# A change to a kernel

A Trainium2 kernel in raw Bass. Each change is traced through the code before it is run; then its result is given, and at the end why.

## The inputs

From the reference program:

~~~python
D_MODEL = 1024
BATCH = 1
SEQ = 512
DEPTH = 1
HEAD_DIM = 64
NSA_HEADS = 8
NSA_KV_GROUPS = 2
SWA_HEADS = 8
SWA_KV_GROUPS = 2
FOX_HEADS = 8
MIX_WIDTH = 8 * HEAD_DIM
N_BRANCH = 3
Q_BLOCK = 128
CMP_LEN = 32
CMP_STRIDE = 16
CMP_HIDDEN = 256
SLC_LEN = 64
SLC_TOPK = 8
NSA_WINDOW = 256
SWA_WINDOW = 128
N_BUCKETS = 32
MAX_DISTANCE = 128
D_FF = 256 * ((8 * D_MODEL // 3 + 255) // 256)
CONV_WIDTH = 3
RMS_EPS = 1e-6
NEG_INF = -1e30
FORCE_SCORE = 1e9
N_QK_GAINS = 6
KV_A = NSA_KV_GROUPS * HEAD_DIM
KV_B = SWA_KV_GROUPS * HEAD_DIM
IN_SPLITS = (
    ('a_q', NSA_HEADS * HEAD_DIM), ('a_kc', KV_A), ('a_vc', KV_A), ('a_ks', KV_A), ('a_vs', KV_A),
    ('a_kw', KV_A), ('a_vw', KV_A), ('a_gate', NSA_HEADS * 3),
    ('b_q', SWA_HEADS * HEAD_DIM), ('b_k', KV_B), ('b_v', KV_B),
    ('c_q', FOX_HEADS * HEAD_DIM), ('c_k', FOX_HEADS * HEAD_DIM), ('c_v', FOX_HEADS * HEAD_DIM),
    ('c_f', FOX_HEADS),
    ('merge', N_BRANCH * D_MODEL),
)
DEPTH_2 = 2
def setup_inputs(seed=0):
    out = dict(first_inputs(seed))
    for name, value in second_inputs(seed + 1).items():
        if name != "x":
            out[name + "_2"] = value
    return out
def setup_inputs(seed=0):
    import zlib
    import numpy as np
    out = dict(_drawn_inputs(seed))
    spreads = {}
    factors = {'qk_gain': 2.922,
     'sinks': 7.727,
     'conv_b': 3.78,
     'b_ada_2': 2.752,
     'q_scale_2': 8.0,
     'k_scale_2': 8.0,
     'sgu_ln_g_2': 25.069,
     'sgu_ln_b_2': 25.059,
     'b_spatial_2': 25.528,
     'w_branch_a_2': 3.224}
    for name, (base, spread) in spreads.items():
        noise = np.random.default_rng([zlib.crc32(name.encode()), seed]).standard_normal(out[name].shape)
        drawn = base * np.exp(spread * noise) if base else spread * noise
        out[name] = jnp.asarray(drawn.astype(out[name].dtype))
    for name, factor in factors.items():
        out[name] = (out[name] * factor).astype(out[name].dtype)
    return out
~~~

## The kernel

This version passes the check below. Parts that the changes do not touch are left out, as marked.

~~~python
from contextlib import ExitStack
import numpy as np
import concourse.bass as bass
from concourse import mybir
F32 = mybir.dt.float32
R32 = mybir.dt.float32r
ACT = mybir.ActivationFunctionType
ALU = mybir.AluOpType
AX = mybir.AxisListType
P = 128
T = 512
TT = T // P
D = 1024
DK = D // P
# ... lines 15 to 21 left out
N_CMP = 31
CMP_HID = 256
L_TAB = 384
LAYERS = 2
# ... lines 26 to 29 left out
SHIFT1, SCALE1, GATE1, SHIFT2, SCALE2, GATE2 = [i * DK for i in range(6)]
# ... lines 31 to 34 left out
AT_ONES = 2 * MAX_NORMED - 2
# ... lines 36 to 41 left out
def shape_constants():
# ... lines 43 to 45 left out
    block = ((p // HD) == (c // HD)).astype(np.float32)
# ... lines 47 to 77 left out
    before = (np.arange(P)[:, None] < np.arange(P)[None, :]).astype(np.float32)
# ... lines 79 to 87 left out
    for first in (0, 32):
# ... lines 89 to 97 left out
def vectors_by_partition(given):
# ... lines 99 to 106 left out
    first = [twice(given["qk_gain"][0]), turned(given["norm_mix"][0]), turned(given["norm_ffn"][0])]
# ... lines 108 to 117 left out
class Chain:
    def __init__(self, sem, eng):
        self.sem, self.n, self.eng = sem, 0, eng
    def __call__(self, ins):
        ins.then_inc(self.sem, 1)
        self.n += 1
# ... lines 124 to 177 stand in the diff
        self.issued = 0
        total = [0] * self.slots
        self.need = []
        for c, parts in enumerate(chunks):
            total[c % self.slots] += 16 * len(parts)
            self.need.append(total[c % self.slots])
    def slot(self, c, k, n, at=0):
        return self.mem[:, c % self.slots, at:at + k * n].rearrange("p (k n) -> p k n", k=k)
    def run_ahead(self, sp, end):
        for c in range(self.issued, min(end + self.slots, len(self.chunks))):
            if c >= self.slots:
                sp.wait_ge(self.used, c - self.slots + 1)
            for at, k, n, part, src in self.chunks[c]:
                sp.dma_start(self.slot(c, k, n, at)[part], src).then_inc(self.loaded[c % self.slots], 16)
# ... lines 192 to 200 stand in the diff
    def __init__(self, prog, ctx, ring, pieces):
        self.ring, self.pieces = ring, pieces
        self.hi = prog.sb(ctx, "pieces_hi", [P, self.BUFFERS, 4, P], R32)
        self.lo = prog.sb(ctx, "pieces_lo", [P, self.BUFFERS, 4, P], R32)
# ... lines 205 to 213 left out
    def rest(self, dve, s, i):
# ... lines 215 to 218 left out
        if leaves:
            dve.wait_ge(s["lo_ready"], i + 1)
            dve.sem_inc(self.ring.used, 1)
# ... lines 222 to 229 left out
class Modulation:
    def __init__(self, prog, ctx, cond, first, end, buffers):
        self.buffers = buffers
        self.prog, self.cond, self.first, self.end = prog, cond, first, end
        self.views = [rows(prog.dram["w_ada_2"][j // ADA])[:, :, j % ADA * 512:(j % ADA + 1) * 512] for j in range(first, end)]
# ... lines 235 to 243 stand in the diff
        while 4 * self.n_loads < self.all_rows and 4 * (self.n_loads - self.buffers + 1) <= done:
            i = self.n_loads
            if i >= self.buffers:
                act.wait_ge(self.row, 4 * (i - self.buffers + 1))
            part = i % 2 * 4
            act.dma_start(self.mem[:, i % self.buffers, :, :],
                          self.views[i // 2][:, part:part + 4, :]).then_inc(self.loaded[i % self.buffers], 16)
            self.n_loads += 1
    def add_rows(self, dve, n):
        for r in range(self.n_rows, min(self.n_rows + n, self.all_rows)):
            j, k, i = r // DK, r % DK, r // 4
            if r % 4 == 0:
                dve.wait_ge(self.loaded[i % self.buffers], 16 * (i // self.buffers + 1))
            if k == 0 and j >= 2:
                dve.wait_ge(self.summed, j - 1)
            if k > 0:
                dve.wait_ge(self.row, r)
            w, acc, c = self.mem[:, i % self.buffers, r % 4, :], self.acc[:, j % 2, :], self.cond[:, k:k + 1]
            if k == 0:
                dve.tensor_scalar(acc, w, c, None, ALU.mult).then_inc(self.row, 1)
            else:
                dve.scalar_tensor_tensor(out=acc, in0=w, scalar=c, in1=acc, op0=ALU.mult, op1=ALU.add).then_inc(self.row, 1)
        self.n_rows = min(self.n_rows + n, self.all_rows)
    def sum_columns(self, pe, done):
        while self.n_sums < min(done, self.all_rows) // DK:
            j = self.n_sums
            pe.wait_ge(self.row, DK * (j + 1))
# ... lines 271 to 273 left out
            last.then_inc(self.summed, 1)
            self.n_sums += 1
    def finish(self, prog, mod, small):
        cols = slice(4 * self.first, 4 * self.end)
        with prog.stage("biased") as (block, s):
            @block.tensor
            def _(pe):
                self.sum_columns(pe, self.all_rows)
            @block.vector
            def _(dve):
                dve.wait_ge(self.summed, self.end - self.first)
                dve.tensor_tensor(mod[:, cols], self.bank[:, :], small[:, cols], ALU.add).then_inc(s["biased"], 1)
                if self.end == ADA * LAYERS:
                    dve.wait_ge(s["biased"], 1)
                    for l in range(LAYERS):
# ... lines 289 to 299 stand in the diff
    return w.rearrange("(k p) n -> p k n", p=P)
ALL, LEFT, RIGHT = slice(0, P), slice(0, HD), slice(HD, P)
class Heads:
    def __init__(self, tiles, normed, turned):
# ... lines 304 to 307 left out
        for n, (j, x, gain) in enumerate(normed):
            self.at_square.setdefault(2 * j + 3, []).append(n)
            self.at_sum.setdefault(2 * j + 4, []).append(n)
# ... lines 311 to 317 left out
def project_heads(prog, ring, tiles, h, end, normed, turned, tables=(), forget=None, sinks=None):
# ... lines 319 to 321 left out
    with ExitStack() as ctx:
# ... lines 323 to 341 left out
        with side as (block, s):
            @block.sync
            def _(sp):
                for table in made:
                    table.load(sp, s)
                if forget:
                    forget.load(sp, s)
                if sinks is not None:
                    sp.dma_start(sinks[:, 0, :], d["sinks"].to_broadcast([P, H])).then_inc(s["sinks_loaded"], 16)
                first = tiles[0][0]
                for i, table in enumerate(made):
                    ring.run_ahead(sp, first + i + 1)
                    table.write(sp, s)
                ring.run_ahead(sp, end)
            if forget:
                @block.gpsimd
                def _(pool):
                    forget.clear_rows(pool, s)
            @block.tensor
            def _(pe):
                def wait_emptied(j):
                    pe.wait_ge(s["emptied_dve"] if j % 2 == 0 else s["emptied_act"], j // 2 + 1)
                def sum_squares(n):
                    pe.wait_ge(s["squared"], n + 1)
                    first = AT_ONES - 2 * n
# ... lines 367 to 401 left out
            def _(act):
# ... lines 403 to 407 left out
                def square(n):
                    j, x, gain = normed[n]
# ... lines 410 to 479 left out
    def __init__(self, prog, ctx, line, tables, group, reach, order):
        self.prog, self.tables, self.group, self.order = prog, tables, group, order
        self.width = tables.shape[2]
        self.first = 1 + (H + 2) * order
        self.tab = prog.sb(ctx, f"tab_{order}", [33, H])
        self.hot = prog.sb(ctx, f"hot_{order}", [33, L_TAB])
        self.line = line
# ... lines 487 to 528 left out
    def __init__(self, prog, ctx, f, left, right):
        self.prog, self.f, self.left, self.right = prog, f, left, right
        self.fb = prog.sb(ctx, "fb", [H, 1])
        self.work = prog.sb(ctx, "work", [H, 3, T])
        self.minus = prog.sb(ctx, "minus", [P, T])
# ... lines 534 to 554 left out
        work, left, right, minus, prog = self.work, self.left, self.right, self.minus, self.prog
# ... lines 556 to 582 left out
def attention(prog, units, oT, loads=()):
# ... lines 584 to 587 left out
        summed = prog.ps(ctx, "summed", [P, 2, T])
# ... lines 589 to 600 left out
                def _(sp):
                    for dst, view in loads:
                        sp.dma_start(dst, view).then_inc(s["side_loaded"], 16)
                    sp.wait_ge(s["side_loaded"], 16 * len(loads))
# ... lines 605 to 699 left out
                        dve.tensor_scalar(probs, probs, a, x["factor"], ALU.mult, ALU.mult).then_inc(s["scaled"], 1)
# ... lines 701 to 715 left out
    return dict(q=q, k=k, n=n, v=v, tile=tile, opens=opens, closes=closes, bias=bias, extra=extra, sink=sink,
                minus_sink=minus_sink, factor=factor, first=first, last=last)
# ... lines 718 to 737 left out
    for which in range(2):
# ... lines 739 to 751 left out
    for part in range(2):
# ... lines 753 to 758 left out
def opening(prog, ring, params, x_tok, square, gather, xT, x_loaded, gain, heads_gains, query_scales, cond, h):
    nc, d = prog.nc, prog.dram
    hi, lo = h
    with ExitStack() as ctx:
# ... lines 763 to 768 left out
        with prog.stage(*[f"x_loaded_{t}" for t in range(TT)], "params_loaded", "square_loaded", "gather_loaded", "filled",
# ... lines 770 to 772 left out
            def _(sp):
                sp.dma_start(params[:, :], d["vectors"]).then_inc(s["params_loaded"], 16)
                for t in range(TT):
                    sp.dma_start(x_tok[:, t, :], d["x"][0, t * P:(t + 1) * P, :]).then_inc(s[f"x_loaded_{t}"], 16)
                sp.dma_start(square[:, :], d["cst_square"]).then_inc(s["square_loaded"], 16)
                sp.dma_start(gather[:, :], d["cst_norm"][:, 0:AT_SELECT]).then_inc(s["gather_loaded"], 16)
                sp.dma_start(select[:, :], d["cst_norm"][0:N_ROWS, AT_SELECT:NORM_W]).then_inc(s["gather_loaded"], 16)
                ring.run_ahead(sp, 0)
                sp.dma_start(xT[:, :, :], d["x_turned"]).then_inc(x_loaded, 16)
                sp.wait_ge(s["gather_loaded"], 32)
            @block.gpsimd
            def _(pool):
                pool.memset(prog.eps[:, :], RMS_EPS).then_inc(s["filled"], 1)
                pool.memset(prog.ones[:, :], 1.0)
                pool.memset(prog.ln_eps[:, :], LN_EPS)
                pool.memset(prog.zeros[:, :], 0.0)
                pool.wait_ge(s["gather_loaded"], 32)
                pool.tensor_copy(prog.select[:, :], select[:, :])
            @block.tensor
            def _(pe):
                pe.wait_ge(s["square_loaded"], 16)
                for m in range(DK):
                    side = m // 4
                    pe.wait_ge(s["scaled_dve"], 2 * side + 2)
                    pe.wait_ge(s["scaled_act"], 2 * side + 2)
                    for t in range(TT):
                        last = pe.transpose(banks[:, m, t * P:(t + 1) * P], x_hat[:, t, m * P:(m + 1) * P], prog.ident[:, :])
                    last.then_inc(s["turned"], 1)
            @block.scalar
            def _(act):
# ... lines 803 to 817 left out
                for m in range(DK):
                    act.wait_ge(s["turned"], m + 1)
                    act.activation(hi[:, m, :], banks[:, m, :], ACT.Copy, scale=gain[:, m:m + 1]).then_inc(s["hi_ready"], 1)
            @block.vector
            def _(dve):
# ... lines 823 to 834 left out
                for m in range(DK):
                    dve.wait_ge(s["hi_ready"], m + 1)
                    dve.scalar_tensor_tensor(out=lo[:, m, :], in0=banks[:, m, :], scalar=gain[:, m:m + 1],
                                             in1=hi[:, m, :].bitcast(F32), op0=ALU.mult, op1=ALU.subtract)
def first_block(prog, xT, mod, params, square):
    nc, d = prog.nc, prog.dram
# ... lines 841 to 844 left out
    with ExitStack() as ctx:
# ... lines 846 to 852 stand in the diff
        conv_w = small[:, at_taps:at_taps + 3 * FT].rearrange("p (i f) -> p i f", i=3)
# ... lines 854 to 856 left out
        with ExitStack() as mixers:
            oT = prog.sb(mixers, "oT", [P, 3, 4, T])
            heads = mixers.enter_context(ExitStack())
# ... lines 860 to 871 left out
            heads.close()
            with ExitStack() as merged:
# ... lines 874 to 876 left out
                residual_product(prog, ring, at["w_out"], y, xT, ada=ada, x_loaded=x_loaded,
                                 norm=(oT[:, 2, 0:3, :], norm_ffn, ffn_sums, *h))
                ada.finish(prog, mod, ada_small)
        with ExitStack() as ffn:
            spread = prog.sb(ffn, "spread", [P, T])
            ada = Modulation(prog, ffn, cond, ADA_MERGE, ADA * LAYERS, 3)
# ... lines 883 to 893 stand in the diff
    return [(chunk, w[:, :, start + i * P:start + (i + 1) * P], [(ALL, WHOLE, dst[:, i, :])])
            for i in range(dst.shape[1])]
def twin_tiles(ring, chunk, stride, start, dst, shifted=False):
    w = ring.slot(chunk, DK, stride)
    parts = []
    for g in range(2):
        parts.append((half(g), WHOLE, dst[LEFT, g, :]))
        if shifted:
            parts.append((half(g), slice(1, T), dst[RIGHT, g, 0:T - 1]))
        else:
            parts.append((half(g), WHOLE, dst[RIGHT, g, :]))
    return [(chunk, w[:, :, start:start + P], parts)]
def mixer_a(prog, ring, at, h, oT, gains, pos, tables_b):
    nc, d = prog.nc, prog.dram
    with ExitStack() as ctx:
# ... lines 909 to 935 left out
        for m in range(H // 2):
            for t in range(TT):
                tile = (m, slice(t * P, (t + 1) * P))
                for branch in range(3):
                    for h in (2 * m, 2 * m + 1):
# ... lines 941 to 957 left out
                        else:
                            n = 7 + 8 * t
                            first = 415 - P * t
                            units.append(unit(query, kcT[side, g, 0:n], n, [(n, vc[0:n, g, :])], tile,
                                              bias=tables[:, h, first:first + 16 * (n - 1) + 1:16],
                                              factor=factors[:, h:h + 1] if t == 0 else gate, **ends))
        attention(prog, units, oT[:, 0, :, :])
def compress(prog, ring, at, cT, kcT, vc, pos, gain, tables, near, w_tok, factors):
    nc, d = prog.nc, prog.dram
    with ExitStack() as ctx:
        w2 = prog.sb(ctx, "w2", [P, 2, 2, HD])
        window = prog.sb(ctx, "window", [P, 2, 16, 2 * N_CMP])
        hid = prog.sb(ctx, "hid", [P, 2, 2, 2 * N_CMP])
# ... lines 971 to 981 left out
        with prog.stage("loaded", "window_ready", "hidden_ready", "gelu_made", "hidden_turned", "gelu_ready", "keys_made", "out_ready", "keys_ready",
                        "squared", "summed", "root_ready", "rstd_ready", "spread_ready") as (block, s):
            @block.sync
            def _(sp):
                for which in range(2):
                    sp.dma_start(w2[:, which, :, :], rows(d["cmp_w2"][0, which], 2)).then_inc(s["loaded"], 16)
                ring.run_ahead(sp, at["cmp_w1"] + 2)
            @block.tensor
            def _(pe):
# ... lines 991 to 1018 left out
                first = AT_ONES
# ... lines 1020 to 1132 left out
def merge_branches(prog, ring, c0, h, oT, y, n_branch, ada=None):
# ... lines 1134 to 1155 left out
            def _(sp):
                ring.run_ahead(sp, c0 + n)
# ... lines 1158 to 1248 left out
def residual_product(prog, ring, c0, y, xT, factor=None, ada=None, x_loaded=None, norm=None):
# ... lines 1250 to 1262 left out
            def _(sp):
                ring.run_ahead(sp, c0 + 2)
            if norm:
                @block.gpsimd
                def _(pool):
                    pool.wait_ge(s["squared"], 1)
                    for m in range(1, DK - 1):
                        pool.wait_ge(s["squared"], m + 1)
                        if m >= 2:
                            pool.wait_ge(s["gathered"], m - 1)
                        pool.tensor_tensor(squares[:, 2, :], squares[:, 2, :], squares[:, m % 2, :],
                                           ALU.add).then_inc(s["gathered"], 1)
# ... lines 1275 to 1376 left out
                def _(sp):
                    ring.run_ahead(sp, c0 + (FH + 1) // 2)
                @block.gpsimd
                def _(pool):
                    if opens:
                        pool.wait_ge(s["spread_ready"], 1)
                    for m in range(FH):
                        pool.wait_ge(s["gelu_ready"], m + 1)
                        pool.tensor_tensor(taps[:, m % 2, :], taps[:, m % 2, :], spread[:, :],
                                           ALU.mult).then_inc(s["scaled"], 1)
# ... lines 1387 to 1497 left out
            banks = prog.ps(down, "down", [P, 4, T])
# ... lines 1499 to 1508 left out
                def _(sp):
                    ring.run_ahead(sp, c1 + DK // 2)
                @block.tensor
                def _(pe):
                    for m in range(DK):
                        if m >= 4:
                            pe.wait_ge(s["added"], m - 3)
                        for j, k in enumerate(starts):
                            split.product(pe, s, n * m + j, banks[:, m % 4, :], hid_hi, hid_lo, k, j == 0, j == n - 1)
                        ada.sum_columns(pe, ada_down + ADA_D * (m - 1))
                @block.scalar
                def _(act):
                    for i in range(n * DK):
                        if i % n == 0:
                            ada.load(act, ada_down + ADA_D * (i // n - 1))
                        split.round(act, s, i)
                @block.vector
                def _(dve):
                    def add(m):
                        dve.wait_ge(s["piece_used"], n * (m + 1))
                        dve.tensor_tensor(xT[:, m, :], banks[:, m % 4, :], xT[:, m, :], ALU.add).then_inc(s["added"], 1)
                    for m in range(DK):
                        for j in range(n):
                            split.rest(dve, s, n * m + j)
                        if m >= 1:
                            add(m - 1)
                        ada.add_rows(dve, ADA_D)
                    add(DK - 1)
# ... lines 1537 to 1540 left out
EXPERTS, TOP, GROUPS, TOP_GROUPS = 64, 8, 8, 4
FF = 256
# ... lines 1543 to 1574 left out
class Experts:
    WHOLE, FIRST, SECOND = range(3)
    def __init__(self, prog, ctx, l):
# ... lines 1578 to 1585 stand in the diff
        return self.mem[:, slot, 0:4 * DK * P].rearrange("p (h k n) -> p h k n", h=2, k=DK)
    def down(self, slot):
# ... lines 1588 to 1593 left out
    def load_up(self, sp, slot, e):
        for m in range(2):
            at = 2 * m * DK * P
            sp.dma_start(self.mem[:, slot, at:at + 2 * DK * P],
                         self.routed[m][self.l, e].rearrange("(p k) n -> p (k n)", p=P)).then_inc(self.up_loaded[slot], 16)
# ... lines 1599 to 1607 stand in the diff
        self.halves = (LEFT, RIGHT)
        self.seats = prog.sb(ctx, "seats", [P, 2, TT, P], R32)
        self.picked = prog.sb(ctx, "picked", [P, TT, 2, 4], R32)
# ... lines 1611 to 1617 stand in the diff
        if b == 1:
            for i, e in enumerate(es):
                dve.tensor_copy(self.picked[:, :, i:i + 1, :], info[:, :, bass.ds(e, 1), :])
        for t in range(TT):
            for i, e in enumerate(es):
                part = self.parts(b)[i]
                last = dve.tensor_scalar(self.seats[:, b, t, part], prog.count[:, 0:part.stop - part.start], firsts[i],
# ... lines 1625 to 1636 left out
    def keep_reads(self, dve, b, out):
        for i, part in enumerate(self.parts(b)):
            last = dve.tensor_scalar(self.read_at[part, b:b + 1], out[part, 4 * i:4 * i + 1], float(T), None, ALU.add)
        return last
    def keep_notes(self, dve, b, j, out):
        for i, part in enumerate(self.parts(b)):
            last = dve.tensor_copy(self.note[part, bass.ds(j, 1), :].rearrange("p a n -> p (a n)"),
                                   out[part, 4 * i + 1:4 * i + 4])
        return last
    def gather(self, prog, pool, b, last_token):
        return pool.indirect_dma_start(self.x[:, b, :], None, prog.dram["tokens"],
# ... lines 1648 to 1656 stand in the diff
    n_rows = N_ROWS
    with ExitStack() as ctx:
# ... lines 1659 to 1690 left out
        with prog.stage(*Split.SEMS, "gather_loaded", "select_ready", "rope_loaded", "tables", "affine_loaded", "h_made", "h_rounded", "h_split", "emptied_dve",
# ... lines 1692 to 1695 left out
            def _(sp):
                ring.run_ahead(sp, 0)
                sp.dma_start(prog.gather[:, :], d["cst_norm"][:, 0:AT_SELECT]).then_inc(s["gather_loaded"], 16)
                sp.dma_start(select[:, :], d["cst_norm"][0:N_ROWS, AT_SELECT:SELECT_2]).then_inc(s["gather_loaded"], 16)
                sp.dma_start(rope[:, :], d["cst_rope"]).then_inc(s["rope_loaded"], 16)
                for i, name in enumerate(("sgu_ln_g_2", "sgu_ln_b_2")):
                    sp.dma_start(affine[:, i, :], d[name][l:l + 1, :].to_broadcast([P, SGU])).then_inc(s["affine_loaded"], 16)
                for dst, src in tables:
                    sp.dma_start(dst, src).then_inc(s["tables"], 16)
                ring.run_ahead(sp, u + 1)
                if tables:
                    sp.wait_ge(s["tables"], 16 * len(tables))
            @block.gpsimd
            def _(pool):
                pool.memset(prog.zeros[:, :], 0.0)
                pool.wait_ge(s["gather_loaded"], 32)
                pool.tensor_copy(prog.select[:, :], select[:, :]).then_inc(s["select_ready"], 1)
            @block.tensor
            def _(pe):
                def sum_squares(n):
                    pe.wait_ge(s["squared"], n + 1)
                    first = AT_ONES - 2 * n
# ... lines 1718 to 1924 left out
            def _(pe):
                for m in range(4):
                    for g in (2 * m, 2 * m + 1):
                        ps = half(g)
                        for t in range(TT):
                            last = pe.matmul(banks[ps, m, t * P:(t + 1) * P], v[:, t, g * HD:(g + 1) * HD],
                                             w_sT[:, g, :], start=True, stop=True)
                    last.then_inc(s["mixed_ready"], 1)
            @block.vector
            def _(dve):
                link = Chain(s["step"], dve)
                for m in range(4):
                    dve.wait_ge(s["mixed_ready"], m + 1)
                    for_each = b_wide[:, m:m + 1, :].to_broadcast([P, TT, P])
                    link(dve.tensor_tensor(work[:, m % 2, :].rearrange("p (t i) -> p t i", t=TT),
                                           banks[:, m, :].rearrange("p (t i) -> p t i", t=TT), for_each, ALU.add))
                    link(dve.tensor_tensor(oT[:, m, :], oT[:, m, :], work[:, m % 2, :], ALU.mult))
def route_tokens(prog, experts, passes, late_norms, mod, xT, rw, rb, shared_down, shared_down_loaded,
                 hid, sel, seat, info, plan, base):
    nc, d = prog.nc, prog.dram
    gain, shift = late_norms[:, 0, :], late_norms[:, 1, :]
    with ExitStack() as ctx:
# ... lines 1947 to 1976 left out
        before, index = prog.before, prog.index
# ... lines 1978 to 1985 left out
        with prog.stage("shared_loaded", "folded", "rows_turned", "stats_ready", "moments_ready", "root_ready", "rstd_ready",
                        "offset_ready", "normalised_act", "normalised_dve", "early", "back_made", "x_made", "h_made", "made", "made_copied", "made_turned", "scored", "step", "h_turned",
                        "h_copied", "stored", "gate_made", "up_made", "silu_ready", "chosen", "counted", "cols_ready",
                        "plan_turned", "plan_ready", "cleared", "matched", "found", "noted",
                        "read_noted", "go") as (block, s):
            find_ps = [banks[:, 1 + b, 0:8] for b in range(2)]
            def experts_of(eng, b):
                return [eng.value_load(plan[0:1, at:at + 1], min_val=0, max_val=EXPERTS - 1)
                        for at in ((0,) if b == 0 else (P, P + 1))]
            @block.gpsimd
            def _(pool):
                pool.memset(passes.x[:, :, :], 0.0).then_inc(s["cleared"], 1)
                last_token = pool.to_reg(T - 1)
                pool.wait_ge(s["cleared"], 1)
                pool.wait_ge(s["stored"], 16)
                for b in range(2):
                    pool.wait_ge(s["read_noted"], b + 1)
                    pool.sem_inc(s["go"], 1)
                    passes.gather(prog, pool, b, last_token).then_inc(passes.gathered[b], 16)
            @block.sync
            def _(sp):
                for j in range(2):
                    sp.dma_start(shared_up[:, j, :, :], rows(experts.shared[j])).then_inc(s["shared_loaded"], 16)
                sp.dma_start(shared_down[:, :, :], rows(experts.shared[2], 2)).then_inc(shared_down_loaded, 16)
                sp.wait_ge(s["h_copied"], 2 * TT)
                sp.dma_start(d["tokens"].rearrange("(t p) n -> p t n", p=P), h_tok[:, :, :]).then_inc(s["stored"], 16)
                sp.wait_ge(s["plan_ready"], 1)
                experts.first_loads(sp, plan)
                sp.wait_ge(s["stored"], 16)
# ... lines 2015 to 2121 left out
            def _(dve):
# ... lines 2123 to 2256 left out
                for i, (own, other) in enumerate((((1, 0), (0, 0)), ((0, 1), (1, 1)))):
                    first = firsts[:, 1 - i:2 - i]
# ... lines 2259 to 2282 left out
                for b in range(2):
                    dve.wait_ge(s["found"], b + 1)
                    passes.keep_reads(dve, b, find_ps[b]).then_inc(s["read_noted"], 1)
                    passes.keep_notes(dve, b, b, find_ps[b]).then_inc(s["noted"], 1)
                shared_hidden(0)
                shared_hidden(1)
def routed_experts(prog, experts, passes, seat, info, plan, base):
    nc, d = prog.nc, prog.dram
    with ExitStack() as ctx:
        note, x, gathered, halves = passes.note, passes.x, passes.gathered, passes.halves
        share = prog.sb(ctx, "share", [P, P])
        write_at = ctx.enter_context(nc.sbuf_tensor(f"write_at_{prog.stages}", [P, 2], mybir.dt.uint32))
        xT = prog.sb(ctx, "x_turned", [P, 2, DK, P])
        gated = prog.sb(ctx, "gated", [P, 2, FF])
        hid = prog.sb(ctx, "hid_seats", [P, 2, FF])
# ... lines 2298 to 2301 left out
        up_ps = prog.ps(ctx, "up_ps", [P, 2, T])
        hid_ps = prog.ps(ctx, "hid_ps", [P, T])
# ... lines 2304 to 2312 stand in the diff
            def end_of(eng):
                return eng.value_load(plan[0:1, 2 * P:2 * P + 1], min_val=15, max_val=31)
            def past(j, n):
                return not isinstance(j, int) or j >= n
            def all_waited(eng, sems, n):
                for sem in sems:
                    eng.wait_ge(sem, n)
# ... lines 2320 to 2357 left out
                    pool.sem_inc(s["go"], 1)
# ... lines 2359 to 2364 left out
                    pool.sem_inc(s["go"], 1)
# ... lines 2366 to 2389 left out
            def _(pe):
# ... lines 2391 to 2407 left out
                def up(r, b):
# ... lines 2409 to 2429 left out
                def down(r, b):
# ... lines 2431 to 2530 left out
            def _(dve):
# ... lines 2532 to 2561 left out
                def weigh(r, b):
# ... lines 2563 to 2571 left out
                    dve.wait_ge(s["shared_out"], j + 1)
                    dve.tensor_scalar(y[:, b, 0:512], y_ps[:, 0, :], share[:, bass.ds(j, 1)], None,
                                      ALU.mult).then_inc(s["y_dve"], 1)
                for sem in (s["matched"], s["read_noted"], s["noted"]):
                    dve.sem_inc(sem, 2)
# ... lines 2577 to 2602 left out
                with dve.Fori(2, last) as r:
                    both(r)
# ... lines 2605 to 2611 stand in the diff
    with ExitStack() as ctx:
        rows_sb = prog.sb(ctx, "rows_sb", [P, 2 * TT, half_r, D])
# ... lines 2614 to 2618 left out
        if out is not None:
# ... lines 2620 to 2622 left out
        with prog.stage(*[f"loaded_{j}" for j in range(2 * TT)], "halved", "paired", "turned", "updated", "rows_made",
# ... lines 2624 to 2631 left out
            def _(sp):
                for j in range(2 * TT):
                    t, part = j // 2, j % 2
                    sp.dma_start(rows_sb[:, j, :, :],
                                 results[t, :, part * half_r:(part + 1) * half_r, :]).then_inc(s[f"loaded_{j}"], 16)
                    if out is not None and j == 1:
                        for i in range(2):
                            sp.dma_start(norm_rows[:, i, :], rows_of_norm[i].to_broadcast([P, D])).then_inc(
# ... lines 2640 to 2699 left out
            def _(act):
                for t in range(TT):
# ... lines 2702 to 2711 left out
                    if out is None:
                        for m in range(DK if t < TT - 1 else 4):
                            if m % 4 == 0:
                                act.wait_ge(s["backed"], 2 * t + m // 4 + 1)
                            act.activation(xT[:, m, tile(t)], banks[:, 6 + m // 4, (m % 4) * P:(m % 4 + 1) * P],
                                           ACT.Identity, bias=shift[:, m:m + 1],
                                           scale=gain[:, m:m + 1]).then_inc(s["applied"], 1)
            def finish_rows(eng, t, scaled, finished, n):
                eng.wait_ge(s["normalised"], 2 * t + 2)
                eng.tensor_tensor(done_rows[:, t, :], rows_hat[:, t % 2, :], norm_rows[:, 0, :],
                                  ALU.mult).then_inc(s[scaled], 1)
# ... lines 2723 to 2731 stand in the diff
            @block.vector
            def _(dve):
# ... lines 2734 to 2740 left out
                def update(t):
                    for m in range(DK):
                        if m % 4 == 0:
                            dve.wait_ge(s["turned"], DK * (2 * t + 1) + m + 4)
                        dve.scalar_tensor_tensor(out=xT[:, m, tile(t)], in0=sums(t, m), scalar=factor[:, m:m + 1],
                                                 in1=xT[:, m, tile(t)], op0=ALU.mult, op1=ALU.add).then_inc(s["updated"], 1)
# ... lines 2747 to 2779 left out
def second_block(prog, xT, all_mod, late, out):
    nc, d = prog.nc, prog.dram
    with ExitStack() as ctx:
# ... lines 2783 to 2785 left out
        prog.before, prog.count, prog.index, prog.limits, prog.steps, prog.behind, prog.absent, prog.turns = [
            lists[:, sum(LISTS[0:i]):sum(LISTS[0:i + 1])] for i in range(len(LISTS))]
# ... lines 2788 to 2791 left out
        for l in range(LAYERS):
            mod = all_mod[:, 6 * DK * l:6 * DK * (l + 1)]
            small = late[:, 32 + l * SMALL:32 + (l + 1) * SMALL]
            norms = small[:, 0:4 * DK].rearrange("p (i k) -> p i k", i=4)
            qk = small[:, 4 * DK:4 * DK + 2]
            with ExitStack() as mixer:
# ... lines 2798 to 2801 left out
                with ExitStack() as heads:
# ... lines 2803 to 2810 left out
                    token_inputs(prog, ring, at, l, xT, mod, h, qk, tables if l == 0 else [], qT, kT, v_tok,
# ... lines 2812 to 2815 left out
                                   [(w_sT[:, :, :], d["gating_weights"][l]), (b_wide[:, :, :], d["gating_shifts"][l])])
                    spatial_gating(prog, w_sT, b_wide, v, oT[:, 1, :, :])
# ... lines 2818 to 2831 stand in the diff
                info = prog.sb(moe, "info", [P, TT, EXPERTS, 4], R32)
                base = prog.sb(moe, "base", [P, 2, P])
                plan = moe.enter_context(nc.sbuf_tensor(f"plan_{prog.stages}", [1, 2 * P + 1], mybir.dt.int32))
                passes = Passes(prog, moe)
# ... lines 2836 to 2856 stand in the diff
    dram["tokens"] = nc.dram_tensor("tokens", [T, D], F32, kind="Internal").ap()
    dram["results"] = nc.dram_tensor("results", [T * TOP, D], F32, kind="Internal").ap()
    with ExitStack() as ctx:
        square = prog.sb(ctx, "square", [P, CST_W])
        prog.ones = prog.sb(ctx, "ones", [P, P])
        prog.eps = prog.sb(ctx, "eps", [P, 1])
        prog.ln_eps = prog.sb(ctx, "ln_eps", [P, 1])
        prog.ident = square[:, IDENT:IDENT + P]
        prog.block_ones = square[:, BLOCK:BLOCK + P]
        prog.window = square[:, WIN:WIN + P]
        prog.causal = square[:, CAUSAL:CAUSAL + T]
        prog.seen = square[:, SEEN:SEEN + 1]
        prog.fox = square[:, FOXSEL:FOXSEL + H]
        xT = prog.sb(ctx, "xT", [P, DK, T])
        mod = prog.sb(ctx, "all_mod", [P, 6 * DK * LAYERS])
# ... lines 2872 to 2880 left out
def kernel(**inputs):
# ... lines 2882 to 2884 left out
    arrays, dram = {}, {}
# ... lines 2886 to 2891 left out
    for name, a in given.items():
        arrays[f"in_{name}_dram"] = a
        dram[name] = nc.dram_tensor(f"in_{name}_dram", a.shape, mybir.dt.from_np(a.dtype), kind="ExternalInput").ap()
# ... lines 2895 to 2897 left out
~~~

## The check

Each version is built for the chip and then run in the instruction-level simulator with its race detector on. The run must end, and the outputs must be finite and agree with the reference within bounds. A version can fail by a data race, a semaphore race, a deadlock, NaN or inf, wrong values, a read of memory that it has not written, or a refusal by the build. The simulator fills memory that was never written with NaN and refuses most reads of bytes that still belong to an earlier tile.

## Change 1, to the kernel above

~~~diff
--- before.py
+++ after.py
@@ -124,54 +124,63 @@
         self.eng.wait_ge(self.sem, self.n)
 class Program:
     def __init__(self, nc, dram):
-        self.nc, self.dram, self.previous, self.stages = nc, dram, None, 0
+        self.nc, self.dram, self.stages = nc, dram, 0
+        self.retired = []
     def sb(self, ctx, name, shape, dtype=F32):
         return ctx.enter_context(self.nc.sbuf_tensor(f"{name}_{self.stages}", shape, dtype))
     def ps(self, ctx, name, shape):
         return ctx.enter_context(self.nc.psum_tensor(f"{name}_{self.stages}", shape, F32))
-    def stage(self, *names, pool_dma=()):
-        return Stage(self, names, pool_dma)
+    def stage(self, *names):
+        return Stage(self, names)
+    def semaphores(self, names):
+        holder = ExitStack()
+        return holder, [holder.enter_context(self.nc.semaphore(f"{name}_{self.stages}")) for name in names]
+    def retire(self, holder, sems):
+        self.retired.append((holder, sems))
     def finish(self):
-        with Stage(self, (), ()):
+        with Stage(self, (), drains=True):
             pass
-        self.previous = None
+        self.close_retired()
+    def close_retired(self):
+        for holder, sems in self.retired:
+            holder.close()
+        self.retired = []
+def runs_of(numbers):
+    out = []
+    for n in sorted(numbers):
+        if out and out[-1].stop == n:
+            out[-1] = range(out[-1].start, n + 1)
+        else:
+            out.append(range(n, n + 1))
+    return out
 class Stage:
-    def __init__(self, prog, names, pool_dma):
-        self.prog, self.names, self.pool_dma = prog, names + pool_dma, pool_dma
+    def __init__(self, prog, names, drains=False):
+        self.prog, self.names, self.drains = prog, names, drains
     def __enter__(self):
-        nc = self.prog.nc
-        self.holder = ExitStack()
-        self.prog.stages += 1
-        self.sems = [self.holder.enter_context(nc.semaphore(f"{n}_{self.prog.stages}")) for n in self.names]
-        self.block = nc.Block()
-        block = self.block.__enter__()
-        before = self.prog.previous
-        if before is not None and before.sems:
-            @block.sync
-            def _(sp):
-                for name, sem in zip(before.names, before.sems):
-                    if name not in before.pool_dma:
-                        sp.sem_clear(sem)
-        if before is not None and before.pool_dma:
-            @block.gpsimd
-            def _(pool):
-                for name, sem in zip(before.names, before.sems):
-                    if name in before.pool_dma:
-                        pool.dma_reset(range(sem.num, sem.num + 1))
-                        pool.sem_clear(sem)
-        return block, dict(zip(self.names, self.sems))
+        prog = self.prog
+        prog.stages += 1
+        self.holder, self.sems = prog.semaphores(self.names)
+        self.block = prog.nc.Block(no_gpsimd_drain=not self.drains)
+        return self.block.__enter__(), dict(zip(self.names, self.sems))
     def __exit__(self, *exc):
-        self.block.__exit__(*exc)
+        prog, block = self.prog, self.block
         if exc[0] is None:
-            if self.prog.previous is not None:
-                self.prog.previous.holder.close()
-            self.prog.previous = self
+            gone = [sem.num for holder, sems in prog.retired for sem in sems]
+            if gone:
+                @block.sync
+                def _(sp):
+                    for run in runs_of(gone):
+                        sp.sem_clear(run)
+        block.__exit__(*exc)
+        if exc[0] is None:
+            prog.close_retired()
+            prog.retire(self.holder, self.sems)
 class Ring:
     def __init__(self, prog, ctx, chunks, slots, size):
         self.nc, self.chunks, self.slots = prog.nc, chunks, slots
         self.mem = prog.sb(ctx, "weights", [P, slots, size])
-        self.loaded = [ctx.enter_context(prog.nc.semaphore(f"weights_loaded_{i}")) for i in range(slots)]
-        self.used = ctx.enter_context(prog.nc.semaphore("weights_used"))
+        self.holder, sems = prog.semaphores([f"weights_loaded_{i}" for i in range(slots)] + ["weights_used"])
+        self.loaded, self.used = sems[0:slots], sems[slots]
         self.plan()
     def plan(self):
         chunks = self.chunks
@@ -192,9 +201,8 @@
         self.issued = max(self.issued, min(end + self.slots, len(self.chunks)))
     def wait(self, eng, c):
         eng.wait_ge(self.loaded[c % self.slots], self.need[c])
-    def clear(self, sp):
-        for sem in self.loaded + [self.used]:
-            sp.sem_clear(sem)
+    def retire(self, prog):
+        prog.retire(self.holder, self.loaded + [self.used])
 class Split:
     SEMS = ("hi_ready", "lo_ready", "piece_used")
     BUFFERS = 3
@@ -235,9 +243,9 @@
         self.mem = prog.sb(ctx, "ada_weights", [P, self.buffers, 4, 512])
         self.acc = prog.sb(ctx, "ada_acc", [P, 2, 512])
         self.bank = prog.ps(ctx, "ada_sums", [P, 4 * (end - first)])
-        self.loaded = [ctx.enter_context(prog.nc.semaphore(f"ada_loaded_{first}_{i}")) for i in range(self.buffers)]
-        self.row = ctx.enter_context(prog.nc.semaphore(f"ada_row_{first}"))
-        self.summed = ctx.enter_context(prog.nc.semaphore(f"ada_summed_{first}"))
+        self.holder, sems = prog.semaphores([f"ada_loaded_{first}_{i}" for i in range(buffers)] +
+                                            [f"ada_row_{first}", f"ada_summed_{first}"])
+        self.loaded, (self.row, self.summed) = sems[0:buffers], sems[buffers:]
         self.all_rows = DK * (end - first)
         self.n_loads = self.n_rows = self.n_sums = 0
     def load(self, act, done):
@@ -289,11 +297,7 @@
                         for scale in (SCALE1, SCALE2):
                             part = mod[:, 6 * DK * l + scale:6 * DK * l + scale + DK]
                             dve.tensor_scalar(part, part, 1.0, None, ALU.add)
-        with prog.stage("none") as (block, s):
-            @block.sync
-            def _(sp):
-                for sem in self.loaded + [self.row, self.summed]:
-                    sp.sem_clear(sem)
+        prog.retire(self.holder, self.loaded + [self.row, self.summed])
 def split_pair(prog, ctx):
     return [prog.sb(ctx, name, [P, DK, T], R32) for name in ("h_hi", "h_lo")]
 def rows(w, k=DK):
@@ -846,7 +850,7 @@
         pos = late[:, 0:32].rearrange("p (w l) -> p w l", w=2)
         cond = ada_small[:, 6 * DK * LAYERS:6 * DK * LAYERS + DK]
         ring = Ring(prog, ctx, chunks, 3, 32 * P)
-        x_loaded = ctx.enter_context(nc.semaphore("x_turned_loaded"))
+        x_holder, (x_loaded,) = prog.semaphores(["x_turned_loaded"])
         at_norm, at_taps = 6, 6 + 2 * DK
         gains = small[:, 0:6]
         norm_mix, norm_ffn = small[:, at_norm:at_norm + DK], small[:, at_norm + DK:at_taps]
@@ -883,11 +887,8 @@
             for part in range(2):
                 conv_ffn(prog, ring, at, part, h, xT, conv_w, conv_b, ada, ffn_sums, spread)
             ada.finish(prog, mod, ada_small)
-        with prog.stage("none") as (block, s):
-            @block.sync
-            def _(sp):
-                ring.clear(sp)
-                sp.sem_clear(x_loaded)
+        ring.retire(prog)
+        prog.retire(x_holder, [x_loaded])
 WHOLE = slice(0, T)
 def feature_tiles(ring, chunk, stride, start, dst):
     w = ring.slot(chunk, DK, stride)
@@ -1578,8 +1579,8 @@
         d = prog.dram
         self.l = l
         self.mem = prog.sb(ctx, "experts", [P, 3, EXPERT])
-        self.up_loaded = [ctx.enter_context(prog.nc.semaphore(f"up_loaded_{i}")) for i in range(3)]
-        self.down_loaded = [ctx.enter_context(prog.nc.semaphore(f"down_loaded_{i}")) for i in range(3)]
+        self.holder, sems = prog.semaphores([f"{part}_loaded_{i}" for part in ("up", "down") for i in range(3)])
+        self.up_loaded, self.down_loaded = sems[0:3], sems[3:6]
         self.shared = [d["ws_gate_2"][l], d["ws_up_2"][l], d["ws_down_2"][l]]
         self.routed = [d["w_gate_2"], d["w_up_2"], d["w_down_2"]]
     def up(self, slot):
@@ -1599,9 +1600,8 @@
     def load_down(self, sp, slot, e):
         sp.dma_start(self.mem[:, slot, 4 * DK * P:6 * DK * P],
                      self.routed[2][self.l, e].rearrange("(p k) n -> p (k n)", p=P)).then_inc(self.down_loaded[slot], 16)
-    def clear(self, sp):
-        for sem in self.up_loaded + self.down_loaded:
-            sp.sem_clear(sem)
+    def retire(self, prog):
+        prog.retire(self.holder, self.up_loaded + self.down_loaded)
 class Passes:
     def __init__(self, prog, ctx):
         nc = prog.nc
@@ -1611,7 +1611,8 @@
         self.note = prog.sb(ctx, "note", [P, P, 3])
         self.read_at = ctx.enter_context(nc.sbuf_tensor(f"read_at_{prog.stages}", [P, 2], mybir.dt.uint32))
         self.x = prog.sb(ctx, "x_seats", [P, 2, D])
-        self.gathered = [ctx.enter_context(nc.semaphore(f"gathered_{b}")) for b in range(2)]
+        self.holder, sems = prog.semaphores(["gathered_0", "gathered_1", "scattered_0", "scattered_1"])
+        self.gathered, self.scattered = sems[0:2], sems[2:4]
     def parts(self, b):
         return (ALL,) if b == 0 else self.halves
     def select(self, prog, dve, b, es, firsts, seat, info):
@@ -1648,9 +1649,9 @@
                                        bass.IndirectOffsetOnAxis(ap=self.read_at[:, b:b + 1], axis=0),
                                        bounds_check=last_token, oob_is_err=False)
     def clear(self, pool):
-        for sem in self.gathered:
-            pool.dma_reset(range(sem.num, sem.num + 1))
-            pool.sem_clear(sem)
+        for run in runs_of([sem.num for sem in self.gathered + self.scattered]):
+            pool.dma_reset(run)
+            pool.sem_clear(run)
 def token_inputs(prog, ring, at, l, xT, mod, h, qk, tables, qT, kT, v_tok, zT, uT, v):
     nc, d = prog.nc, prog.dram
     h_hi, h_lo = h
@@ -2304,9 +2305,8 @@
         y_ps = prog.ps(ctx, "y_ps", [P, 2, T])
         with prog.stage("matched", "found", "noted", "read_noted", "turned", "copied_dve", "copied_act",
                         "up_made_0", "up_made_1", "up_made_2", "silu_ready", "hid_ready", "hid_turned", "hid_copied",
-                        "down_made_0", "down_made_1", "down_made_2", "write_noted", "y_dve", "y_act", "go", "shared_out",
-                        pool_dma=("scattered_0", "scattered_1")) as (block, s):
-            scattered = (s["scattered_0"], s["scattered_1"])
+                        "down_made_0", "down_made_1", "down_made_2", "write_noted", "y_dve", "y_act", "go", "shared_out") as (block, s):
+            scattered = passes.scattered
             up_made = ((s["up_made_0"],), (s["up_made_1"], s["up_made_2"]))
             down_made = ((s["down_made_0"],), (s["down_made_1"], s["down_made_2"]))
             whole, first, second = experts.WHOLE, experts.FIRST, experts.SECOND
@@ -2605,7 +2605,7 @@
                 product(last, 0)
                 weigh(end, 1)
                 weigh(last, 0)
-def combine(prog, shared_down, hid, shared_loaded, xT, factor, gain, shift, rows_of_norm, out):
+def combine(prog, passes, shared_down, hid, shared_loaded, xT, factor, gain, shift, rows_of_norm, out):
     nc, d = prog.nc, prog.dram
     results = d["results"].rearrange("(t p r) n -> t p r n", p=P, r=TOP)
     half_r = TOP // 2
@@ -2723,9 +2723,10 @@
                 eng.wait_ge(s[scaled], n)
                 eng.tensor_tensor(done_rows[:, t, :], done_rows[:, t, :], norm_rows[:, 1, :],
                                   ALU.add).then_inc(s[finished], 1)
-            if out is not None:
-                @block.gpsimd
-                def _(pool):
+            @block.gpsimd
+            def _(pool):
+                passes.clear(pool)
+                if out is not None:
                     pool.wait_ge(s["norm_loaded"], 32)
                     for t in range(TT - 1):
                         finish_rows(pool, t, "scaled", "finished", t + 1)
@@ -2818,14 +2819,11 @@
                 y = [prog.sb(mixer, name, [P, DK, T], R32) for name in ("y_hi", "y_lo")]
                 merge_branches(prog, ring, at["merge"], h, oT, y, 2)
                 residual_product(prog, ring, at["w_out"], y, xT, mod[:, GATE1:GATE1 + DK])
-                with prog.stage("none") as (block, s):
-                    @block.sync
-                    def _(sp):
-                        ring.clear(sp)
+                ring.retire(prog)
             with ExitStack() as summed, ExitStack() as moe:
                 shared_down = prog.sb(summed, "shared_down", [P, 2, D])
                 hid = prog.sb(summed, "hid_shared", [P, 2, T])
-                shared_loaded = summed.enter_context(nc.semaphore("shared_down_loaded"))
+                shared_holder, (shared_loaded,) = prog.semaphores(["shared_down_loaded"])
                 experts = Experts(prog, moe, l)
                 sel = prog.sb(moe, "chosen", [P, TT, EXPERTS])
                 seat = prog.sb(moe, "seat", [P, TT, EXPERTS])
@@ -2836,21 +2834,13 @@
                 route_tokens(prog, experts, passes, norms, mod, xT, router[:, l, :, :], rb[:, l, :], shared_down, shared_loaded,
                              hid, sel, seat, info, plan, base)
                 routed_experts(prog, experts, passes, seat, info, plan, base)
-                with prog.stage("none") as (block, s):
-                    @block.sync
-                    def _(sp):
-                        experts.clear(sp)
-                    @block.gpsimd
-                    def _(pool):
-                        passes.clear(pool)
+                experts.retire(prog)
                 moe.close()
-                combine(prog, shared_down, hid, shared_loaded, xT, mod[:, GATE2:GATE2 + DK], norms[:, 2, :],
+                combine(prog, passes, shared_down, hid, shared_loaded, xT, mod[:, GATE2:GATE2 + DK], norms[:, 2, :],
                         norms[:, 3, :], [d["ln2_g_2"][l:l + 1, :], d["ln2_b_2"][l:l + 1, :]],
                         out if l == LAYERS - 1 else None)
-                with prog.stage("none") as (block, s):
-                    @block.sync
-                    def _(sp):
-                        sp.sem_clear(shared_loaded)
+                passes.holder.close()
+                prog.retire(shared_holder, [shared_loaded])
 def build(nc, dram, out):
     prog = Program(nc, dram)
     dram["scratch"] = nc.dram_tensor("scratch", [H, P * L_TAB], F32, kind="Internal").ap()
~~~

### Trace

1. The hunks, in order.
   - `Program`/`Stage`: semaphores go on a `retired` list. They are cleared by sync at the end of the next stage instead of at its start. `nc.Block(no_gpsimd_drain=not self.drains)` is new, and `pool_dma` goes.
   - `Ring`: `loaded` and `used` come from `prog.semaphores`; `clear` becomes `retire`.
   - `Modulation`: `loaded`, `row` and `summed` likewise; its "none" stage goes.
   - `first_block`: `x_loaded` likewise; its "none" stage goes.
   - `Experts`: six semaphores, retired.
   - `Passes`: gains `scattered_0/1`; `clear` resets and clears four numbers.
   - `routed_experts`: `scattered` is taken from `passes`.
   - `combine`: a Pool block in every layer begins with `passes.clear(pool)`.
   - `second_block`: three "none" stages go; `passes.holder.close()` follows `combine`.
   No tile, bank or product index changes.

2. Can a stage semaphore be cleared while in use? Take stages 1, 2 and 3. At the exit of stage 1 `retired` is empty, so nothing is cleared, and `prog.retire(self.holder, self.sems)` stores S1. Stage 2 allocates S2 while S1 is held, so the numbers differ. At its exit `gone` is S1, sync clears it after its stage 2 work, and the block ends. `close_retired` then frees S1 and S2 is stored. Stage 3 may reuse S1's numbers, but the clear lies before the block end that separates it from stage 3. The waits on S1 lie before the block end of stage 1. Both sides of the clear are bounded.

3. Is `gone` computed at the right moment? It is built before `block.__exit__` and before the current stage is retired. The current numbers cannot be in it. `runs_of([4,5,7])` gives range(4,5), then range(4,6), then range(7,8). The test `out[-1].stop == n` joins only adjacent numbers, so no live number falls inside a run.

4. Are the ring's semaphores retired only after their last use? In `first_block`, `ring.retire(prog)` follows the last `ada.finish`, and in `second_block` it follows `residual_product`. The next stage is `route_tokens`, which does not use that ring. All issued chunks are consumed by products of earlier stages, so their DMA increments have been waited for: `need[c]` is a cumulative 16 per part. The removed "none" stages held only clears, so no data wait goes with them.

5. Does `Modulation` clear too early? `finish` runs its "biased" stage, in which DVE waits `self.summed`, and then retires. In the first use more stages follow; in the second use the following stage clears them. `buffers` is the constructor's argument, and `sems[buffers:]` holds exactly two entries for `(self.row, self.summed)`. The new names carry `prog.stages`, so a second ring does not collide by name.

6. `x_loaded`: the DMA in `opening` increments it by 16 and crosses blocks. `residual_product` receives it as `x_loaded`; its wait is in left-out lines. The added clear comes after all FFN stages, later than that use. The place is equivalent to the old one.

7. `Passes`: the constructor unpacks four semaphores, `gathered` from 0:2 and `scattered` from 2:4. `scattered` starts at 0 in both versions, since `route_tokens` increments only `gathered[b]`. For layer 1, `Passes` is built anew after layer 0's four were cleared in `combine` and then closed. Reuse finds zeros.

8. Can `passes.clear(pool)` at the start of `combine` race with a DMA or wait? The gather and scatter users sit in `route_tokens` and `routed_experts`, one block end earlier. Old code also reset the scatter semaphores in the first block after `routed_experts`. The final scatter waits are in left-out lines. In `combine` itself Pool issues no DMA on these numbers; its next wait is on `norm_loaded`, raised by sync. `moe.close()` frees SBUF before `combine`, but `self.holder` is no longer tied to that context, so the numbers remain held.

9. Are the numbers cleared twice? `passes` is never passed to `prog.retire`; only `holder.close()` is called. `experts.retire` puts six others on the list, and sync clears these at the end of `combine`. The two sets are disjoint. `shared_loaded` is retired after `combine`, its last user, and is cleared by the next layer's first stage or by `finish`.

10. End of kernel: `Stage(self, (), drains=True)` allocates nothing, clears the last retired set and closes it. `close_retired` then closes the empty holder. All semaphores end at zero.

11. What depends on the dropped Pool drain? In `opening`, `pool.memset(prog.ones[:, :], 1.0)` and `pool.tensor_copy(prog.select[:, :], select[:, :])` carry no increment, and `filled` covers only `eps`. Later stages read `ones` and `select` from other engines, and the local `select` tile's bytes are freed. For `select`, which the next stage reads, the order must therefore come from the block's closing barrier. The Trainium skill's PSUM page states that a sequencer-only increment does not prove completion, while one on a drain does. The Tile notes describe an all-engine barrier as "leader/follower drain+wait across 5 engines", a barrier that drains by itself. Whether `no_gpsimd_drain` removes that drain or only an additional one for Pool's DMA work is not printed. This place stays open as a possible data race.

12. Other Pool work is better covered. `taps` products increment `scaled`, `squares` sums increment `gathered`, and the second block's `select` copy increments `select_ready`. `clear_rows` receives `s`, but its body is left out. The completion of a DMA issued by sync does not depend on a Pool drain.

13. Capacity: retirement holds at most the previous stage, one ring and some singles beside the current stage. The largest printed stage list is near 35 names, so the total is below the 256 semaphores on the core that the Trainium skill's overview gives, of which some are reserved.

14. Weighing. The clears, lifetimes and list handling close on every printed path. The riskiest access is the later read of `prog.ones` and `prog.select` after an unsignalled Pool write; the block's barrier orders it if that barrier drains on its own. If it does not, the first failure would be a data race from `opening`. The printed lines favour a pass, with that risk kept.

Verdict before the run: it passes the check (chance of passing: 66 in 100).

### Result

The version failed with a data race.

~~~text
RaceCondition: Single-core race (core 0)
READ(zeros_0) without proper synchronization with prior op WRITE(zeros_0) which is Pool instruction #8, but this READ is only synchronized with Pool instructions through #5.
Prior Instruction I-70 :  PL Memset out=[dt.float32@zeros_0_set:[[512, 128], [1, 512]]] mode=Const constant=0 
Current Instruction I-680 : ACT Activation wait:S[line_ready_0_2]>=1 out=[dt.float32@oT_0_set+2048:[[6144, 128], [1, 256]]] in=[dt.float32@zeros_0_set:[[512, 128], [1, 256]], dt.float32@line_1_set:[[3072, 128], [1, 1]], 1, 0] func=ActivationFunctionType.Identity  update:S[edge_ready_0_2]++1
~~~

## Trying a fix

Step 11 found this. The message's WRITE, Pool instruction #8, is the memset of `prog.zeros` in `opening`; #5 fits the `eps` memset under `filled`. `no_gpsimd_drain=not self.drains` set it off. Pool must await its own writes before the block ends, and likewise in `token_inputs`.

~~~diff
--- before.py
+++ after.py
@@ -771,5 +771,5 @@
         rstd = prog.sb(ctx, "rstd", [P, TT])
         banks = prog.ps(ctx, "turned", [P, DK, T])
-        with prog.stage(*[f"x_loaded_{t}" for t in range(TT)], "params_loaded", "square_loaded", "gather_loaded", "filled",
+        with prog.stage(*[f"x_loaded_{t}" for t in range(TT)], "params_loaded", "square_loaded", "gather_loaded", "filled", "pool_filled",
                         "squared", "root_ready", "rstd_ready", "scaled_dve", "scaled_act", "turned",
                         "hi_ready") as (block, s):
@@ -788,9 +788,10 @@
             def _(pool):
                 pool.memset(prog.eps[:, :], RMS_EPS).then_inc(s["filled"], 1)
-                pool.memset(prog.ones[:, :], 1.0)
-                pool.memset(prog.ln_eps[:, :], LN_EPS)
-                pool.memset(prog.zeros[:, :], 0.0)
+                pool.memset(prog.ones[:, :], 1.0).then_inc(s["pool_filled"], 1)
+                pool.memset(prog.ln_eps[:, :], LN_EPS).then_inc(s["pool_filled"], 1)
+                pool.memset(prog.zeros[:, :], 0.0).then_inc(s["pool_filled"], 1)
                 pool.wait_ge(s["gather_loaded"], 32)
-                pool.tensor_copy(prog.select[:, :], select[:, :])
+                pool.tensor_copy(prog.select[:, :], select[:, :]).then_inc(s["pool_filled"], 1)
+                pool.wait_ge(s["pool_filled"], 4)
             @block.tensor
             def _(pe):
@@ -1712,4 +1713,5 @@
                 pool.wait_ge(s["gather_loaded"], 32)
                 pool.tensor_copy(prog.select[:, :], select[:, :]).then_inc(s["select_ready"], 1)
+                pool.wait_ge(s["select_ready"], 1)
             @block.tensor
             def _(pe):
~~~

Four increments meet the wait for 4, so Pool reaches the end of `opening` only after its writes, and the block's barrier carries that order to later readers. The wait on `select_ready` does the same in `token_inputs`. One semaphore is added, and no wait forms a cycle. The remaining risk is a second unawaited Pool access in left-out lines, such as `clear_rows` or the last scatters, so a pass is likely but not certain. Chance of passing: 77 in 100.

The patched version passed the check.

The pass confirms that Pool's own wait, followed by the block end, orders these writes; the patched version was not run on a chip. It cures the fault and keeps the drains off, giving up only Pool's freedom to reach the block end early. "Pool must await its own writes" is too strong: a drain, or counted waits in the readers, would also do. The `token_inputs` wait was not tested alone. The memset of `prog.zeros` there has no increment of its own; the wait covers it through the copy that follows it in Pool's queue.

## Why change 1 failed

The deciding rule is that a barrier without a drain does not prove an engine's writes complete. The run's message shows it, and the Trainium skill's PSUM page says the same of sequencer increments. Before the change, `nc.Block()` drained Pool at each block end, which protected the unsignalled writes.

On a chip the order is equally unguaranteed, but the reader comes hundreds of instruction ids later. Whether a stale read would occur is unclear and not run.

The trace in hindsight. Step 11 reached the right place and then left it open. It quoted `pool.memset(prog.ones[:, :], 1.0)` and the copy to `prog.select`, and passed over `pool.memset(prog.zeros[:, :], 0.0)` between them. Step 12 named the second block's `select` copy and its `select_ready`, and passed over the memset of `prog.zeros` in `token_inputs`, which has no increment.

It leaned on a description of a loop back edge, "leader/follower drain+wait across 5 engines", which belongs to another layer than this kernel's `nc.Block`. Step 14 then counted the unanswered question in favour of a pass.

The printed code already pointed the other way. The parameter is named `no_gpsimd_drain`, and the change sets `drains=True` only for the last stage in `finish`. Three of the four memsets have no increment, so with the drain gone nothing printed in `opening` tells a later stage that they have completed. The patched version supplies that with `pool_filled`.

Steps 2 and 3, on the clears and the numbers in `gone`, hold.

To carry over. When a change removes the Pool drain at block ends, list every Pool write, and every Pool read of bytes that are reused later, and find the completion wait that orders it before each conflicting access in a later block. An increment that nobody waits for does not count. A barrier counts only if it is shown to include a drain of Pool, or if before it Pool has executed a drain after those writes, or Pool or another engine in the barrier has waited for those Pool writes.
